# A change to a kernel

A Trainium2 kernel in raw Bass. Each change is traced through the code before it is run; then its result is given, and at the end why.

## The inputs

From the reference program:

~~~python
D_MODEL = 1024
BATCH = 1
SEQ = 512
DEPTH = 2
GRID_W = 64
CTX_LEN = 256
HEAD_DIM = 64
GQA_Q_HEADS = 8
GQA_KV_HEADS = 2
GQA_GROUP = GQA_Q_HEADS // GQA_KV_HEADS
DIFF_HEADS = 4
DIFF_V_DIM = 2 * HEAD_DIM
CONV_CH = 512
CONV_WIDTH = 31
D_FF = -(-8 * D_MODEL // (3 * 256)) * 256
Q_BLOCK = 128
ROPE_THETA = 10000.0
EPS = 1e-6
ATTN_SCALE = HEAD_DIM ** -0.5
GQA_Q_W = GQA_Q_HEADS * HEAD_DIM
GQA_KV_W = GQA_KV_HEADS * HEAD_DIM
DIFF_QK_W = DIFF_HEADS * 2 * HEAD_DIM
DIFF_V_W = DIFF_HEADS * DIFF_V_DIM
CONV_IN_W = 2 * CONV_CH
IN_WIDTHS = (GQA_Q_W, GQA_KV_W, GQA_KV_W, DIFF_QK_W, DIFF_QK_W, DIFF_V_W, CONV_IN_W)
D_IN = sum(IN_WIDTHS)
IN_OFFSETS = tuple(int(v) for v in np.cumsum(IN_WIDTHS)[:-1])
N_BRANCH = 3
kernel_name = "hybrid_gqa_diffattn_conformer_prefix_dit"
~~~

The reference program's inputs, by name, type and shape:

~~~text
x: float32 [1, 512, 1024]
c: float32 [1, 1024]
ctx: float32 [1, 256, 1024]
c_ctx: float32 [1024]
w_mod: float32 [2, 1024, 6144]
b_mod: float32 [2, 6144]
g_norm1: float32 [2, 1024]
w_in: float32 [2, 1024, 3328]
w_gate: float32 [2, 1024, 3072]
b_gate: float32 [2, 3072]
g_q_gqa: float32 [2, 64]
g_k_gqa: float32 [2, 64]
g_q_diff: float32 [2, 64]
g_k_diff: float32 [2, 64]
lambda_q1: float32 [2, 64]
lambda_k1: float32 [2, 64]
lambda_q2: float32 [2, 64]
lambda_k2: float32 [2, 64]
g_subln: float32 [2, 128]
w_dw: float32 [2, 31, 512]
b_dw: float32 [2, 512]
g_conv_ln: float32 [2, 512]
b_conv_ln: float32 [2, 512]
w_a: float32 [2, 512, 1024]
w_b: float32 [2, 512, 1024]
w_c: float32 [2, 512, 1024]
w_out: float32 [2, 1024, 1024]
g_norm2: float32 [2, 1024]
w_ffn_in: float32 [2, 1024, 5632]
w_ffn_out: float32 [2, 2816, 1024]
~~~

## The kernel

This version passes the check below. Parts that the changes do not touch are left out, as marked.

~~~python
from contextlib import ExitStack, contextmanager
import math
import numpy as np
import concourse.bass as bass
from concourse import mybir
F32 = mybir.dt.float32
F32R = mybir.dt.float32r
ALU = mybir.AluOpType
ACT = mybir.ActivationFunctionType
AX_X = mybir.AxisListType.X
P = 128
D = 1024
# ... lines 13 to 15 left out
TOK = LAT + CTX
# ... lines 17 to 21 left out
CC = CONV_CH // P
# ... lines 23 to 28 left out
FILL = {
    (0, "gate"): [8, 4, 4, 8, 4, 4, 8, 4, 4, 8, 4, 4],
    (1, "gate"): [4, 4, 4, 4, 4, 4, 4, 4],
# ... lines 32 to 37 left out
SECOND = [[1, 3, 3, 1, 1, 3, 3, 1, 2, 3, 3, 2], [1, 1, 3, 1, 1, 3, 2, 0]]
IN_TILES = 26
GROUPS = [[(0, 4), (4, 4), (8, 4), (12, 4), (16, 4), (20, 2)], [(0, 8), (8, 8), (16, 6)]]
SLOTS, STAGES = 3, 2
KEEP_BUSY = [(0, 0), (2, 5), (6, 5), (2, 4)]
OPS = ("A11", "S3", "A12", "S1", "S2", "A22", "S4")
OPERANDS = ("B11", "T3", "B21", "T1", "T2", "T4", "B22")
ROLES = "acadbcd"
VECTOR_LOWS = (0, 1, 3)
def plain(l, g):
    return 0 if l == 0 and g else GROUPS[l][g][1]
EARLY = 4
AHEAD = [(1, 2, 3), (1, 2, 3, 4)]
LIGHT = [(0, 2), (0, 0), (0, 2), (5, 0)]
HEAD_TAPS = [{7: [(0, 0), (0, 0), (0, 0), (0, 3), (0, 3), (0, 6)]},
             {4: LIGHT, 5: LIGHT, 6: LIGHT, 7: [(0, 3), (0, 3), (0, 2), (0, 4)]}]
MERGE_TAPS = [[1] * 4 + [9] * 12, [1] * 4 + [7] * 9 + [6] * 3]
MOD_GROUP = 256
MOD_GROUPS = 6 * D // MOD_GROUP
MOD_FIRST = 2 * D // MOD_GROUP
SH1, SC1, GT1, SH2, SC2, GT2 = range(6)
# ... lines 59 to 68 stand in the diff
SOON_SLOTS = [3, 4]
V_C = 0
V_BMOD = V_C + KC * 2
V_G = V_BMOD + DEPTH * 6 * KC * 2
V_BGATE = V_G + DEPTH * 2 * KC * 2
V_GQK = V_BGATE + DEPTH * 24
V_GSUB = V_GQK + DEPTH * 4
V_BDW = V_GSUB + DEPTH
V_GLN = V_BDW + DEPTH * CC
V_BLN = V_GLN + DEPTH * CC
V_LAM = V_BLN + DEPTH * CC
VECS = V_LAM + DEPTH * 4 * HEAD
K_COS, K_SIN, K_ONES, K_BLOCK, K_ID = 0, LAT, 2 * LAT, 2 * LAT + P, 2 * LAT + 2 * P
CONSTS = 2 * LAT + 3 * P
class Counts:
    def __init__(self, banks):
        self.n, self.loops, self.banks = {}, [], banks
    def at(self, name, off=0):
        v = self.n.get(name, 0) + off
        for i, per in self.loops:
            if per.get(name):
                v = i * per[name] + v
        return v
    def pair(self, name, off=0):
        return self.banks[name][self.n.get(name, 0) + off]
    def step(self, name, k=1):
        self.n[name] = self.n.get(name, 0) + k
# ... lines 96 to 103 left out
def merge_order(l):
    half = lambda q, here=True: [("mod", q, None)] if l == 0 and here else []
    order = [("gate", 0, j) for j in range(EARLY)]
    for b in range(2):
        for j in range(KC):
            here = b == 0 and j >= EARLY
            order += half(0, here) + ([("gate", b, j)] if b or j >= EARLY else [])
            order += half(1, here) + [("branch", b, j)]
    order += [("gate", 2, j) for j in AHEAD[l]] + [("gate", 2, 0)]
    for j in range(KC):
        order += ([("gate", 2, j)] if j and j not in AHEAD[l] else []) + [("branch", 2, j)]
    return order
def weight_tiles(upto=None):
    w = []
    for l in range(DEPTH):
        w += [KC * P] * 26
        if l == upto:
# ... lines 121 to 123 left out
        for g, (_, n) in enumerate(GROUPS[l]):
            w += [KC * P] * (2 * plain(l, g)) + [0] * (7 * (n - plain(l, g)) // 2) + [n * P] * KC
# ... lines 126 to 128 left out
def feature_pairs():
    out = []
    for l in range(DEPTH):
        at = len(weight_tiles(l)) + len(merge_order(l)) + KC
        for g, (k0, n) in enumerate(GROUPS[l]):
            at += 2 * plain(l, g)
            out += [(l, g, k0 + plain(l, g) + i, 2 * at + 7 * i) for i in range(n - plain(l, g))]
            at += 7 * (n - plain(l, g)) // 2 + KC
    return out
def merge_tiles(l, b, j):
    order = merge_order(l)
    last = order.index(("branch", b, j))
    first = max([i + 1 for i in range(last) if order[i][0] == "branch"], default=EARLY)
    start = len(weight_tiles(l))
    return start + first, start + last
def near_tiles(l):
    return merge_tiles(l, 0, 0)[1] + SLOTS, merge_tiles(l, 1, KC - 1)[1] + 1
# ... lines 146 to 149 left out
def build(nc, xT, vecs, consts, wdw, w_mod, w_in, w_gate, w_br, w_out, w_fi, w_fo, out):
    x_next = nc.dram_tensor("x_next", (P, KC, LAT), F32).ap()
    with ExitStack() as ctx:
# ... lines 153 to 155 left out
        def S(name):
            if name not in sems:
                sems[name] = ctx.enter_context(nc.semaphore("s_" + name))
            return sems[name]
        with nc.sbuf_tensor("UNDERF", [P, 4 * KC * TOK - 2 * MOD_FIRST * KC * P], F32), \
                nc.sbuf_tensor("FIRST", [P, 2 * MOD_FIRST, KC * P], F32) as FIRST:
            pass
        with nc.sbuf_tensor("UNDER", [P, 2 * KC * TOK], F32), nc.sbuf_tensor("SOONB", [P, 2 * KC * TOK], F32) as SOONB:
            pass
        H = sb("H", [P, 2, KC, TOK], F32R)
        RB = sb("RB", [P, 2 * KC * TOK], F32R)
        WHI = sb("WHI", [P, SLOTS, KC * P], F32R)
        WLO = sb("WLO", [P, SLOTS, KC * P], F32R)
        STG = sb("STG", [P, STAGES, KC * P], F32)
        with nc.sbuf_tensor("UNDERX", [P, 4 * TOK], F32), nc.sbuf_tensor("XP", [P, 2 * 6 * 256], F32R) as XP:
            pass
        X = sb("X", [P, KC, TOK], F32)
        M = sb("M", [P, KC * TOK], F32)
        with nc.sbuf_tensor("UT", [P, CC * UW], F32R) as UT:
            pass
        U = sb("U", [P, CC * UW], F32)
        G = sb("G", [P, TOK], F32)
# ... lines 178 to 184 left out
        SCX = sb("SCX", [P, 4 * KC + P - 4], F32R)
# ... lines 186 to 195 left out
        QB = RB[:, 0:4 * TOK].rearrange("p (b s t) -> p b s t", b=2, s=2)
        KB = RB[:, 4 * TOK:8 * TOK].rearrange("p (b s t) -> p b s t", b=2, s=2)
        VB = RB[:, 8 * TOK:12 * TOK].rearrange("p (b s k d) -> p b s k d", b=2, s=2, k=6)
        PT = RB[:, 12 * TOK:16 * TOK].rearrange("p (s k q) -> p s k q", s=2, k=6)
        PTS = [[PT[:, s] for s in range(2)],
# ... lines 201 to 203 left out
        VGM = RB[:, 8 * TOK:10 * TOK].rearrange("p (k m c) -> p k m c", k=6, m=2)
# ... lines 205 to 209 left out
        MM = M[:, 0:KC * TOK].rearrange("p (k t) -> p k t", k=KC)
# ... lines 211 to 216 left out
        SCW = v4(K, K_COS, KC, 32)
# ... lines 218 to 234 left out
        aux = [ps("aux0", 512), ps("aux1", 512)]
# ... lines 236 to 238 left out
        def ranges(l, wide):
            if l == 0:
                return [(0, 384), (384, 384)]
            return [(0, LAT), (LAT, CTX)] if wide else [(0, LAT)]
# ... lines 243 to 254 left out
        kind_of = lambda j: "gqa" if j < 4 else "diff" if j < HEADS else "gate"
# ... lines 256 to 259 left out
        def next_tiles(l, j):
            wide, slim = ranges(l, True), ranges(l, False)
            if j == HEADS:
                return [(f"m{i}", slim) for i in range(EARLY)]
            return ([("q", slim), ("a", slim)] if j < 4 else
                    [("k", wide), ("q", slim), ("v", wide), ("g", slim)])
        def slot_steps(l, j):
            return SECOND[l] if j == 1 else FILL[l, kind_of(j)]
        def slot_ends(l, j):
            fill, done, out, total = slot_steps(l, j), 0, [], OPENING[l] if j == 1 else 0
            ends = [(name, r, r == len(rngs) - 1) for name, rngs in next_tiles(l, j) for r in range(len(rngs))]
# ... lines 271 to 297 left out
        def raw_steps():
            out = []
            for g in range(len(GROUPS[0])):
                out += [("up", (g, f), RAW_UP[f]) for f in range(plain(0, g))]
                out += [("pair", (g, i), n) for i, n in enumerate(RAW_PAIR[g])]
                out += [("down", (g, j), RAW_DOWN[g][j]) for j in range(KC)]
# ... lines 304 to 323 left out
        def down_banks(g, j):
            kind = "acc" if j % 2 else "aux"
            return [(kind, *banks[kind][at[("down", g, j), i]], at[("down", g, j), i]) for i in range(nr(0))]
# ... lines 327 to 352 left out
        at = {}
        half_end = []
# ... lines 355 to 359 left out
        first_pair = [min([p for p, q in enumerate(pair_list) if q[0] == l], default=None) for l in range(DEPTH)]
        def pairs_of(l, g):
            return [p for p, q in enumerate(pair_list) if q[:2] == (l, g)]
# ... lines 363 to 367 left out
        def half_slot(t, x):
            return t[:, x // 2 % SLOTS, x % 2 * 512:x % 2 * 512 + 512]
        def turn_of(p):
            return 1 - (p - pairs_of(*pair_list[p][0:2])[0]) % 2
# ... lines 372 to 381 left out
        BANK = {"a": sco[0][:, 0:512], "b": sco[0][:, 512:1024], "c": sco[1][:, 0:512], "d": sco[1][:, 512:1024]}
        HALF = TOK // 2
        BR4 = RB[:, 0:8 * TOK].rearrange("p (s k t) -> p s k t", s=2, k=4)
# ... lines 385 to 406 left out
        def _(sp):
            c = Counts(banks)
            def tile(src, n):
                t = c.at("tile")
                i = load_no[t]
                s = i % STAGES
                for h, (a, w) in enumerate(halves(n)):
                    if i >= STAGES:
                        before = loads[i - STAGES]
                        sp.wait_ge(S("w_split"), made(before, h))
                        if h == 0 and tile_width[before] < tile_width[t]:
                            sp.wait_ge(S("w_split"), made(before, 1))
                    sp.dma_start(STG[:, s, a:a + w], src[:, a:a + w]).then_inc(S(f"w_load{s}_{h}"), 16)
                c.step("tile")
# ... lines 421 to 447 left out
            def pair_load(p):
                l, g, f, _ = pair_list[p]
                before = [v for v in range(p) if turn_of(v) == turn_of(p)]
                for n in range(4):
                    if n == 0 and before:
                        lows_made(before[-1])
                    if turn_of(p) == 0 and p == pairs_of(l, g)[1]:
                        t = next(v for v in reversed(loads) if v < c.at("tile") and load_no[v] % STAGES == n // 2)
                        sp.wait_ge(S("w_split"), made(t, 1))
                    elif n == 0 and turn_of(p) and not before:
# ... lines 458 to 460 left out
            def raws_for(*step, upto=RAWS):
                if step[0] == 0:
                    for i in list(raws(*step))[c.at("raw") - raws(*step).start:upto]:
                        raw(i)
                        c.step("raw")
# ... lines 466 to 479 left out
            for l in range(DEPTH):
# ... lines 481 to 492 left out
                for kind, b, j in merge_order(l):
# ... lines 494 to 496 left out
                    elif kind == "gate":
# ... lines 498 to 515 left out
                    else:
                        sp.dma_start(X[:, ks, 0:LAT], x_next[:, ks, :]).then_inc(S(f"x_back{j}"), 16)
                for g, (k0, n) in enumerate(GROUPS[l]):
                    for f in range(plain(l, g)):
                        for s in range(2):
                            tile(w_fi[l, f * 2 + (2 * k0 + s)], KC * P)
                            if l == 0 and (f, s) == (2, 1):
                                raws_for(l, "up", g, 1, upto=2)
                            elif l == 0 and (f, s) == (3, 0):
                                raws_for(l, "up", g, 1)
                            elif l == 0 and (f, s) == (3, 1):
                                raws_for(l, "up", g, 2, upto=1)
                    pairs, after = pairs_of(l, g), pairs_of(l, g + 1)
                    for i, p in enumerate(pairs[2:]):
                        pair_load(p)
                        raws_for(l, "pair", g, 1 + i)
                    c.step("tile", 7 * len(pairs) // 2)
                    for j in range(KC):
                        if j < STAGES and pairs:
                            lows_made(pairs[-1])
                        if j == 3 and after:
                            pair_load(after[0])
                        tile(w_fo[l, j][:, k0 * P:(k0 + n) * P], n * P)
                        if (l, g) == (0, 0) and j < 3:
                            raws_for(l, "up", g, 2, upto=3 + j)
                        if l == 0 and j == 1 and len(pairs) == 4:
                            raws_for(l, "pair", g, 3)
                        if l == 0 and j >= 2:
                            raws_for(l, "down", g, j - 2)
                    if l == 0:
                        raws_for(l, "down", g, KC - 2)
                        raws_for(l, "down", g, KC - 1)
                    if after:
                        pair_load(after[1])
                        raws_for(l, "pair", g + 1, 0)
                        if len(after) == 2:
                            raws_for(l, "pair", g + 1, 1)
                if l == 0:
                    low, value = low_ready(len(pair_list) - 1, OPS.index("S2"))
                    sp.wait_ge(S(low), value)
                    sp.wait_ge(S("s_add"), 4 * len(pair_list))
                    sp.dma_start(K[:, 0:K_ONES], consts[:, 0:K_ONES]).then_inc(S("angles"), 16)
            for j in range(KC):
                sp.wait_ge(S("x_out"), j + 1)
                sp.dma_start(out[:, j, :], X[:, j, 0:LAT]).then_inc(S("stored"), 16)
            sp.wait_ge(S("stored"), 16 * KC)
        @block.gpsimd
        def _(pool):
            c = Counts(banks)
            def split(n):
                t = c.at("tile")
                s, g = t % SLOTS, load_no[t] % STAGES
                for h, (a, w) in enumerate(halves(n)):
                    pool.wait_ge(S("w_hi"), 2 * t + h + 1)
                    nc.gpsimd.tensor_tensor(WLO[:, s, a:a + w], STG[:, g, a:a + w], WHI[:, s, a:a + w].bitcast(F32),
                                            ALU.subtract).then_inc(S("w_split"), 1)
                c.step("tile")
            def pair_split(p):
                for i, name in enumerate(OPS):
                    if i in VECTOR_LOWS:
                        continue
                    x = pair_list[p][3] + i
                    pool.wait_ge(S("w_hi"), x + 1)
                    nc.gpsimd.tensor_tensor(half_slot(WLO, x), pair_store(p, RAW_PLACE[name]), half_slot(WHI, x).bitcast(F32),
# ... lines 580 to 587 left out
            def attention(l):
                items = attention_items(l)
                for _ in range(len(weight_tiles(l)) - 26 + 4 + SLOTS - c.at("tile")):
# ... lines 591 to 609 left out
            for l in range(DEPTH):
                for t in range(4 + SLOTS if l == 0 else 4):
# ... lines 612 to 620 left out
                for kind, _, _ in merge_order(l)[c.at("tile") - len(weight_tiles(l)):]:
                    if lo <= c.at("tile") < hi:
                        c.step("tile")
                        continue
# ... lines 625 to 630 left out
                for g, (k0, n) in enumerate(GROUPS[l]):
                    for f in range(plain(l, g)):
                        for s in range(2):
                            split(KC * P)
                    for p in pairs_of(l, g):
                        pair_split(p)
                    c.step("tile", 7 * len(pairs_of(l, g)) // 2)
# ... lines 638 to 640 left out
        def _(pe):
# ... lines 642 to 652 left out
            def close_acc(mm, b):
                mm.then_inc(S("acc_full"), 1)
# ... lines 655 to 657 left out
            def open_aux(more=0):
                b = c.at("aux", more) % 2
                n = opened["aux"][b]
                opened["aux"][b] = n + 1
                pe.wait_ge(S(f"aux_free{b}"), n + 1)
                return aux[b]
            def close_aux(mm):
                mm.then_inc(S("aux_full"), 1)
                b = c.at("aux") % 2
                banks["aux"].append((b, opened["aux"][b] - 1))
                c.step("aux")
# ... lines 669 to 672 left out
            def product(dst, lh, ll, rh, rl, first, last, again=False):
                nc.tensor.matmul(dst, lh, rh, start=first, stop=False, skip_group_check=again)
                nc.tensor.matmul(dst, lh, rl, start=False, stop=False, skip_group_check=again)
                return nc.tensor.matmul(dst, ll, rh, start=False, stop=last, skip_group_check=again)
            def wait_half(h):
                pe.wait_ge(S("w_split"), made(c.at("tile"), h))
            def feature_pair(p):
                l, g, f, x = pair_list[p]
                w = HALF
                for i in range(7):
                    if i == 0 and p:
                        pe.wait_ge(S("mix_read"), mix_read(p - 1, "g"))
                    elif i == 1 and p:
                        pe.wait_ge(S("mix_made"), mix_made(p - 1, "c21"))
                    elif i == 2:
                        pe.wait_ge(S("mix_read"), mix_read(p, "y"))
                    elif i == 3 and p:
                        pe.wait_ge(S("mix_made"), mix_made(p - 1, "c12"))
                    elif i == 4 and p:
                        pe.wait_ge(S("mix_made"), mix_made(p - 1, "u"))
                    elif i == 5:
                        pe.wait_ge(S("mix_read"), mix_read(p, "z"))
                    elif i == 6:
                        pe.wait_ge(S("mix_made"), mix_made(p, "v"))
                    name = OPERANDS[i]
                    if p == pairs_of(l, g)[0] and i in (0, 1, 3, 4):
                        pe.wait_ge(S("col_sum"), sum(v < (g, 0) for v in TURN_DOWN))
# ... lines 700 to 703 left out
                    hi_, lo_ = half_slot(WHI, x + i), half_slot(WLO, x + i)
                    first = i in (0, 1, 3, 4)
                    for k in range(4):
                        mm = product(BANK[ROLES[i]][:, 0:w], hi_[:, k * P:(k + 1) * P], lo_[:, k * P:(k + 1) * P],
                                     operand(name, 0)[:, k, :], operand(name, 1)[:, k, :], first and k == 0, k == 3, not first)
                    mm.then_inc(S("mix_full"), 1)
                    half_end.append(("mix_full", 7 * p + i + 1))
            def tile(kn, moving, rngs, ready=None, again=None, between=None, name=None, where=None, gate=False):
                s = c.at("tile") % SLOTS
                where = where or (len(rngs) - 1, kn // 2)
                for n, (a, w) in enumerate(rngs):
                    dst = open_aux() if gate else open_acc()
                    for k in range(kn):
                        if n == 0 and k in (0, kn // 2):
                            wait_half(k // (kn // 2))
                        if ready and n == 0:
                            pe.wait_ge(S(ready[0]), ready[1] + k + 1)
                        if again and n == 1:
                            pe.wait_ge(S(again[0]), again[1] + k + 1)
                        if between and (n, k) == where:
                            between()
                        mm = product(dst[:, 0:w], WHI[:, s, k * P:(k + 1) * P], WLO[:, s, k * P:(k + 1) * P],
                                     moving(0, k)[:, a:a + w], moving(1, k)[:, a:a + w], k == 0, k == kn - 1)
                    at[name, n] = c.at("aux" if gate else "acc")
                    if gate:
                        close_aux(mm)
                    else:
# ... lines 731 to 736 stand in the diff
                odsts = [open_aux(n) for n in range(len(others))]
                keep_busy(dsts[0], busy)
                for step in range(KC + lag):
                    for run, group in ahead.get(step, ()):
                        run(group)
                    for n, k in enumerate((step, step - lag)):
                        if not 0 <= k < KC:
                            continue
                        if k in (0, KC // 2):
                            pe.wait_ge(S("w_split"), made(t + n, k // (KC // 2)))
                        if n == 0:
                            pe.wait_ge(S(sem), ready + k + 1)
                        s = (t + n) % SLOTS
                        for i, (dst, (a, w)) in enumerate(zip(odsts, others) if n else zip(dsts, rngs)):
                            mm = product(dst[:, 0:w], WHI[:, s, k * P:(k + 1) * P], WLO[:, s, k * P:(k + 1) * P],
                                         H[:, 0, k, a:a + w], H[:, 1, k, a:a + w], k == 0, k == KC - 1)
                            if k == KC - 1 and n == 0:
                                at[name, i] = c.at("acc")
                                close_acc(mm, acc.index(dst))
                            elif k == KC - 1:
                                at[other, i] = c.at("aux")
                                close_aux(mm)
                half_end.extend([("acc_full", c.at("acc") + 1)] * 2)
                half_end.extend([("aux_full", c.at("aux"))] * 2)
# ... lines 761 to 765 left out
            def gate_tile(l, b, j, between=None, where=None):
                tile(KC, normed, ranges(l, False), between=between, where=where, name=(l, b, j, "gate"), gate=True)
            def branch_tile(l, b, j, between=None):
                tile(CC, lambda s, k: PAIR[:, HOME[4 * (b % 2) + k], s, :], ranges(l, False), name=(l, b, j, "br"),
                     ready=("bsplit", 8 * l + 4 * b) if b < 2 else ("c_split", CC * l), between=between)
# ... lines 771 to 773 left out
            def turn_pending():
                while c.at("turn") < c.at("mod"):
# ... lines 776 to 783 left out
            def tile_chunks(name, rngs):
                s = c.at("tile") % SLOTS
                for n, (a, w) in enumerate(rngs):
                    dst = open_acc()
                    for k in range(KC):
                        if n == 0 and k in (0, KC // 2):
                            wait_half(k // (KC // 2))
                        mm = product(dst[:, 0:w], WHI[:, s, k * P:(k + 1) * P], WLO[:, s, k * P:(k + 1) * P],
                                     H[:, 0, k, a:a + w], H[:, 1, k, a:a + w], k == 0, k == KC - 1)
                        if k == KC - 1:
                            at[name, n] = c.at("acc")
                            close_acc(mm, acc.index(dst))
                            if n == len(rngs) - 1:
                                half_end.extend([("acc_full", c.at("acc") + 1)] * 2)
                                c.step("tile")
                        yield
            def mod_half(q):
# ... lines 801 to 803 left out
                s = c.at("tile") % SLOTS
                row = 512 * (g % 2)
                for k in range(4):
                    if k % 2 == 0:
                        wait_half(k // 2)
                    for w in (WHI, WLO):
                        mm = nc.tensor.matmul(sco[0][:, row:row + MOD_GROUP], SCX[:, 4 * (4 * q + k):4 * (4 * q + k) + P],
                                              w[:, s, k * MOD_GROUP:(k + 1) * MOD_GROUP],
                                              start=(q == k == 0 and w is WHI), stop=(q == 1 and k == 3 and w is WLO))
                mm.then_inc(S("mod_full"), 1)
                mod_halves.step("mod")
                half_end.extend([("mod_full", mod_halves.at("mod") + 1)] * 2)
                c.step("tile")
                c.step("mod", q)
            def turn_mod():
                g = c.at("turn")
                c.step("turn")
# ... lines 821 to 826 left out
            def turn_soon(n):
                pe.wait_ge(S("soon_w"), 2 * KC * (n + 1))
                if n == 0:
                    pe.wait_ge(S("mod_sum"), 1 + c.at("turn"))
# ... lines 831 to 836 left out
            def turn_cols(n, behind=None):
                pe.wait_ge(S("gv"), 2 * KC * (n + 1))
                if n:
                    pe.wait_ge(S("col_sum"), n)
                if behind is not None:
                    pe.wait_ge(S("mix_made"), mix_made(behind, "c12"))
                    pe.wait_ge(S("mix_read"), mix_read(behind, "g"))
                for s in range(STREAMS[n]):
                    for k in range(KC):
                        t = nc.tensor.transpose(sco[s][:, k * P:(k + 1) * P], GV[n][s][:, k * P:(k + 1) * P], IDENT)
                t.then_inc(S("col_full"), 1)
            def head_sums(p, n, name, uses, kind="acc"):
                pe.wait_ge(S("xsw"), squared(name[0], name[2], name[1], n))
                for i, (a, w) in enumerate(sum_parts(n)):
                    at[name, i] = c.at("aux")
                    close_aux(nc.tensor.matmul(open_aux()[:, 0:w], BLOCK, XS[:, p, a:a + w], start=True, stop=True))
            def turn_v(name, uses):
                wait_free("acc", *uses)
                for i in range(2):
                    dst = open_aux()
# ... lines 857 to 859 left out
                    close_aux(t)
            def scores(l, g, j, q, k0):
# ... lines 862 to 865 left out
                for a, w, o in ([(0, LAT, 0), (LAT, CTX, LAT)] if k0 == 0 else [(LAT, CTX, 0)]):
                    for n, (x, y) in enumerate(((0, 0), (0, 1), (1, 0))):
                        for m in range(2):
                            h = slice(m * HEAD, m * HEAD + HEAD)
                            mm = nc.tensor.matmul(sco[m][:, o:o + w], QB[h, j % 2, x, q:q + P], KB[h, kv, y, a:a + w],
                                                  start=n == 0, stop=n == 2)
                            if n == 2 and (k0 or a):
                                mm.then_inc(S(f"scored{m}"), 1)
                c.step("sc")
            def turn_probs(name, slot, k0, ready):
                c.step(ready)
                pe.wait_ge(S(ready), c.at(ready))
                ks = list(range(k0, 6))
                for i, part in enumerate([ks[0:3], ks[3:6]] if k0 == 0 else [ks]):
                    dst = open_aux()
# ... lines 881 to 883 left out
                    close_aux(t)
            def weigh(name, j, g, k0, turned):
# ... lines 886 to 888 left out
                for k in range(k0, 6):
                    mm = product(dst[:, 0:256], VB[:, kv, 0, k, :], VB[:, kv, 1, k, :],
                                 PTS[0][0][:, k, :], PTS[0][1][:, k, :], k == k0, k == 5)
                at[name] = c.at("acc")
                close_acc(mm, acc.index(dst))
            def weigh_map(l, g, k0, m):
                wait_free("aux", *(at[(l, e, m), p] for e in (g - 1, g) for p in range(2 if k0 == 0 else 1)))
                dst = open_acc()
                for k in range(k0, 6):
                    for s in range(2):
                        mm = nc.tensor.matmul(dst[:, 0:256], VGM[:, k, m, :], PTS[m][s][:, k, :],
                                              start=(k == k0 and s == 0), stop=(k == 5 and s == 1))
                at[l, g, "o", m] = c.at("acc")
                close_acc(mm, acc.index(dst))
            def sub_sums(name, use):
                wait_free("acc", use)
                at[name] = c.at("aux")
                close_aux(nc.tensor.matmul(open_aux()[:, 0:256], ONES, OSQ, start=True, stop=True))
            def attention(l):
# ... lines 908 to 910 left out
                def project(j):
                    for t, rngs in next_tiles(l, j):
                        yield from tile_chunks((l, j, t), rngs)
# ... lines 914 to 960 left out
            def norm(l, k, n):
# ... lines 962 to 968 left out
                dsts = [open_aux(i) for i in range(2)]
                keep_busy(dsts[1], KEEP_BUSY[2 * l + k][0])
                pe.wait_ge(S("nadd"), c.at("nadd"))
                for dst, (a, w, _) in zip(dsts, norm_parts(n)):
                    nc.tensor.matmul(dst[:, 0:w], ONES, MM[:, 0, a:a + w], start=True, stop=False)
                pe.wait_ge(S("nsq"), c.at("nsq"))
                for i, (dst, (a, w, _)) in enumerate(zip(dsts, norm_parts(n))):
                    at["sums", l, k, i] = c.at("aux")
                    close_aux(nc.tensor.matmul(dst[:, 0:w], ONES, MM[:, KC - 1, a:a + w], start=False, stop=True))
            def first_rows(n):
# ... lines 979 to 981 left out
                for k in range(KC):
                    q = slice(32 * (k % 4), 32 * (k % 4) + 32)
                    mm = nc.tensor.matmul(sco[0][q, 512 * (n % 2):512 * (n % 2) + MOD_GROUP], SCW[:, k, :],
                                          FIRST[:, 2 * n + k // 4, k % 4 * MOD_GROUP:(k % 4 + 1) * MOD_GROUP],
                                          start=k < 4, stop=k >= 4)
                mm.then_inc(S("f_full"), 1)
            def first_turn(n):
# ... lines 989 to 991 left out
                for k in range(2):
                    mm = nc.tensor.matmul(sco[1][:, 512 * (n % 2) + 2 * k:512 * (n % 2) + 2 * k + 2],
                                          FROW[n % 2][:, k * P:(k + 1) * P], SEL, start=True, stop=True)
                mm.then_inc(S("f_turned"), 1)
# ... lines 996 to 1012 left out
            for l in range(DEPTH):
                if l:
                    norm(l, 0, TOK)
                wide, slim = ranges(l, True), ranges(l, False)
                n = n_tok(l)
                uses = lambda t, rngs: [at[(l, 0, t), r] for r in range(len(rngs))]
                if paired(l, 0):
                    tile_pair(wide, slim, 2 * KC * l, (l, 0, "k"), (l, 0, "q"),
# ... lines 1021 to 1023 left out
                    tile(KC, normed, wide, name=(l, 0, "v"), where=(0, KC // 2),
                         between=lambda: head_sums(1, TOK, (l, 0, "ks"), uses("k", wide)))
                    head_sums(0, n, (l, 0, "qs"), uses("q", slim), "aux")
                else:
                    tile(KC, normed, wide, ready=("h_ready", 2 * KC * l), name=(l, 0, "k"))
                    tile(KC, normed, slim, name=(l, 0, "q"), between=lambda: head_sums(1, TOK, (l, 0, "ks"), uses("k", wide)))
                    tile(KC, normed, wide, name=(l, 0, "v"), between=lambda: head_sums(0, n, (l, 0, "qs"), uses("q", slim)))
                tile(KC, normed, slim, name=(l, 0, "a"), between=lambda: turn_v((l, 0, "vt"), uses("v", wide)))
                attention(l)
                half = lambda q, here=True: mod_half(q) if l == 0 and here else None
                for b in range(2):
                    for j in range(KC):
# ... lines 1036 to 1040 left out
                        at["turned", l, b, j] = c.at("turn")
                        branch_tile(l, b, j)
                if l == 0:
                    turn_pending()
                    at["turned", l, "mean"] = at["turned", l, "root"] = c.at("turn")
# ... lines 1046 to 1050 left out
                else:
                    at["turned", l, "mean"] = at["turned", l, "root"] = c.at("turn")
# ... lines 1053 to 1055 left out
                    gate_tile(l, 2, 3, between=lambda: conv_sums(l, 1), where=(0, 6))
                    gate_tile(l, 2, 4)
                gate_tile(l, 2, 0, between=turn_pending)
                for j in range(KC):
                    if j and j not in AHEAD[l]:
                        gate_tile(l, 2, j, between=turn_pending)
                    at["turned", l, 2, j] = c.at("turn")
                    branch_tile(l, 2, j, turn_pending)
                turn_pending()
                at["merged", l] = dict(c.n)
                tile_pair(slim, slim, KC * l, (l, "out", 0), (l, "out", 1), "msplit", 3)
                for j in range(2, KC):
                    if l == 0 and j in (3, 7):
                        turn_soon(j // 4)
                    tile(KC, normed, slim)
                norm(l, 1, n)
                for g, (k0, m) in enumerate(GROUPS[l]):
                    for f in range(plain(l, g)):
                        if (g, f) == (0, 0):
                            tile_pair(slim, slim, 2 * KC * l + KC, (l, "up", 0), (l, "up", 1),
                                      busy=KEEP_BUSY[2 * l + 1][1])
                            continue
                        for s in range(2):
                            if l:
                                tile(KC, normed, slim)
                            else:
                                tile(KC, normed, slim, name=(l, "up", 2 * f + s), gate=s == 1)
                    for p in pairs_of(l, g):
# ... lines 1084 to 1096 stand in the diff
        def _(act):
            c = Counts(banks)
            split = Counts(banks)
            def wait_acc():
                b, n = c.pair("acc")
                act.wait_ge(S("acc_full"), c.at("acc") + 2)
                c.step("acc")
                return b
            def wait_aux():
                b, n = c.pair("aux")
                act.wait_ge(S("aux_full"), c.at("aux") + 1)
                c.step("aux")
                return b
            def settle():
                act.sem_inc(S("act_turn"), 1)
            def hi():
                if split.at("half") < 2 * len(tile_width):
                    hi_half()
                    hi_half()
            def hi_half():
                x = split.at("half")
                t, h = divmod(x, 2)
                if x >= 2 * SLOTS:
                    name, value = half_end[x - 2 * SLOTS]
                    if h == 0 or (name, value) != half_end[x - 2 * SLOTS - 1]:
                        act.wait_ge(S(name), value)
                if tile_width[t]:
                    s, i = t % SLOTS, load_no[t]
                    a, w = halves(tile_width[t])[h]
                    act.wait_ge(S(f"w_load{i % STAGES}_{h}"), i // STAGES * 16 + 16)
                    nc.scalar.activation(WHI[:, s, a:a + w], STG[:, i % STAGES, a:a + w], ACT.Copy).then_inc(S("w_hi"), 1)
                else:
# ... lines 1129 to 1134 left out
                    nc.scalar.activation(half_slot(WHI, x), pair_store(p, RAW_PLACE[name]), ACT.Copy).then_inc(S("w_hi"), 1)
# ... lines 1136 to 1140 left out
            def mid_half_hi(p, j):
# ... lines 1142 to 1144 left out
                fn(BR4[:, 0, f - GROUPS[l][g][0], w * j:w * j + w], mix("AB"[j]), ACT.Copy, sem="mix_high")
# ... lines 1146 to 1149 left out
            def feature_pairs_out(ps):
                for p in ps:
                    l, _, _, x = pair_list[p]
                    w = HALF
                    for i in range(7):
# ... lines 1155 to 1161 left out
                        elif i == 1:
# ... lines 1163 to 1167 left out
                        elif i == 2:
# ... lines 1169 to 1186 left out
            def take_aux(use):
                act.wait_ge(S("aux_full"), use + 1)
# ... lines 1189 to 1265 left out
            def attention(l):
# ... lines 1267 to 1274 left out
                def slot(j, s, later=False):
                    if j == HEADS:
                        rngs = dict(next_tiles(l, j))
                        for t, r, done in slot_ends(l, j)[s]:
                            a, w = rngs[t][r]
# ... lines 1280 to 1293 left out
                    rngs = dict(next_tiles(l, j))
                    for t, r, done in ends[s]:
                        a, w = rngs[t][r]
# ... lines 1297 to 1299 left out
                        elif t == "k":
# ... lines 1301 to 1303 left out
                        elif t == "v":
                            evac_copy(XS[:, 1, a:a + w], u, w)
                        elif t == "a":
# ... lines 1307 to 1323 left out
                for g, (j, i, q, k0) in enumerate(items):
# ... lines 1325 to 1348 left out
                    elif i % 2:
# ... lines 1350 to 1390 left out
            def gate(l, b, j):
                for r, (a, w) in enumerate(ranges(l, False)):
# ... lines 1393 to 1395 left out
                    bank = take_aux(at[(l, b, j, "gate"), r])
# ... lines 1397 to 1400 left out
            def gate_ahead(l, j, r):
                a, w = ranges(l, False)[r]
                evac_gate(l, 2, j, at[(l, 2, j, "gate"), r], ahead_store(l, j, a, w), a, w)
# ... lines 1404 to 1506 left out
            for l in range(DEPTH):
                wide, slim = ranges(l, True), ranges(l, False)
# ... lines 1509 to 1515 left out
                for r, (a, w) in enumerate(slim):
# ... lines 1517 to 1526 left out
                for r, (a, w) in enumerate(slim):
# ... lines 1528 to 1532 left out
                for b in range(2):
                    for j in range(KC):
# ... lines 1535 to 1537 left out
                        if b or j >= EARLY:
                            hi()
                            gate(l, b, j)
# ... lines 1541 to 1553 left out
                slim = ranges(l, False)
                if l == 0:
                    hi()
                    for r in range(len(slim)):
# ... lines 1558 to 1562 left out
                    for r in range(len(slim)):
# ... lines 1564 to 1589 left out
                bank, before = banks["aux"][at[(l, 2, AHEAD[l][-1], "gate"), nr(l) - 1]]
                act.wait_ge(S(f"aux_free{bank}"), before + 2)
                fn(ahead_all(l), ahead_all(l), ACT.Sigmoid, sem="presig2")
                gate(l, 2, 0)
                for j in range(KC):
                    if j and j not in AHEAD[l]:
                        hi()
                        gate(l, 2, j)
# ... lines 1598 to 1606 left out
                for j in range(KC):
# ... lines 1608 to 1610 left out
                    elif j:
# ... lines 1612 to 1615 left out
                for g, (k0, m) in enumerate(GROUPS[l]):
                    for f in range(plain(l, g)):
                        hi()
                        for i, (a, w) in enumerate(slim):
# ... lines 1620 to 1624 left out
                        for i, (a, w) in enumerate(slim):
                            if l == 0 or (g, f) == (0, 0):
                                bb, m_ = banks["aux"][at[(l, "up", 2 * f + 1), i]]
# ... lines 1628 to 1632 left out
                            fn((BR if l else BR4)[:, 0, f, a:a + w], T[:, a:a + w], ACT.Copy, sem="midh")
                        if (l, g, f) == (0, 0, 0):
                            block_hi("T1", "T3", "T2")
                        if (l, g, f) == (0, 0, plain(0, 0) - 1):
                            block_hi("T4")
                    feature_pairs_out(pairs_of(l, g))
# ... lines 1639 to 1641 left out
                    for j in range(KC):
                        hi()
                        if squares and j == 1:
                            act.wait_ge(S("gv"), 2 * RAWS)
# ... lines 1646 to 1652 left out
        def _(dve):
# ... lines 1654 to 1778 left out
            def attention(l):
# ... lines 1780 to 1803 left out
                for g, (j, i, q, k0) in enumerate(items):
# ... lines 1805 to 1814 left out
                    elif after:
# ... lines 1816 to 1965 left out
            def residual(l, j, rngs, part, paired=False, down=None):
                for i, (a, w) in enumerate(rngs):
                    if down is not None and j % 2 == 0:
                        _, b, _, u = down_banks(down, j)[i]
                        dve.wait_ge(S("aux_full"), u + 1)
                    elif paired:
                        u = at[(l, "out", 1), i]
                        dve.wait_ge(S("aux_full"), u + 1)
# ... lines 1974 to 1976 left out
                    kind, src = ("aux", aux[b]) if paired or down is not None and j % 2 == 0 else ("acc", acc[b])
# ... lines 1978 to 1982 left out
            def weight_sum(p, name):
# ... lines 1984 to 1991 left out
                elif name in ("S1", "S2") and p:
                    low, value = low_ready(p - 1, OPS.index(name))
                    dve.wait_ge(S(low), value)
                elif name == "S1":
# ... lines 1996 to 2000 left out
            def weight_low(p, i):
                x = pair_list[p][3] + i
                dve.wait_ge(S("w_hi"), x + 1)
                tt(half_slot(WLO, x), pair_store(p, RAW_PLACE[OPS[i]]), half_slot(WHI, x).bitcast(F32), ALU.subtract).then_inc(S("s_low"), 1)
# ... lines 2005 to 2015 left out
            def mid_half_lo(p, j):
# ... lines 2017 to 2020 left out
                tt(BR4[:, 1, k, w * j:w * j + w], mix("AB"[j]), BR4[:, 0, k, w * j:w * j + w].bitcast(F32),
                   ALU.subtract).then_inc(S("mid_chunks" if j else "mid_half"), 1)
                c.step("mid_chunks" if j else "mid_half")
# ... lines 2024 to 2078 left out
            for name in ("madd", "mod_sum", "mid_chunks", "mid_half"):
# ... lines 2080 to 2110 left out
            for l in range(DEPTH):
                wide, slim = ranges(l, True), ranges(l, False)
# ... lines 2113 to 2123 left out
                rope(0, [at[(l, 0, "q"), r] for r in range(len(slim))], "aux" if paired(l, 0) else "acc")
# ... lines 2125 to 2128 left out
                def merge(b, j):
                    for r, (a, w) in enumerate(slim):
                        u = at[(l, b, j, "br"), r]
                        bank, before = banks["acc"][u]
                        gate = G[:, a:a + w]
                        if b == 0 and j < EARLY:
                            gate = MM[:, 4 + j, a:a + w]
                            dve.wait_ge(S("presig"), EARLY * l + j + 1)
                        elif b == 2 and j in AHEAD[l]:
                            gate = ahead_store(l, j, a, w)
                            dve.wait_ge(S("presig2"), l + 1)
                        else:
                            gb, gn = banks["aux"][at[(l, b, j, "gate"), r]]
                            dve.wait_ge(S(f"aux_free{gb}"), gn + 2)
                        dve.wait_ge(S("acc_full"), u + 2)
                        if b == 0:
                            tt(MM[:, j, a:a + w], gate, acc[bank][:, 0:w], ALU.mult).then_inc(S(f"acc_free{bank}"), 1)
                        else:
                            dve.wait_ge(S("madd"), c.at("madd") + 1)
                            tt(T[:, a:a + w], gate, acc[bank][:, 0:w], ALU.mult).then_inc(S(f"acc_free{bank}"), 1)
# ... lines 2149 to 2151 left out
                def mod_groups(upto):
                    while c.at("mod") < upto:
# ... lines 2154 to 2158 left out
                def weights_lo(upto):
                    while near[0] < min(upto, near[1]):
                        t = near[0]
                        s, g = t % SLOTS, load_no[t] % STAGES
                        for h, (a, w) in enumerate(halves(tile_width[t])):
                            dve.wait_ge(S("w_hi"), 2 * t + h + 1)
                            tt(WLO[:, s, a:a + w], STG[:, g, a:a + w], WHI[:, s, a:a + w].bitcast(F32), ALU.subtract).then_inc(S("w_split"), 1)
# ... lines 2166 to 2168 left out
                for b in range(2):
                    for j in range(KC):
                        start, end = merge_tiles(l, b, j)
                        mod_groups(at["turned", l, b, j])
                        if end - start == 3:
                            weights_lo(start + SLOTS + 1)
                        conv_taps(l, MERGE_TAPS[l][KC * b + j])
                        weights_lo(end + SLOTS)
# ... lines 2177 to 2179 left out
                        weights_lo(end + SLOTS + 1)
# ... lines 2181 to 2228 left out
                    merge(2, j)
                    for i in {4: (0, 1, 2), 5: (3, 4, 5), 6: (6, 7)}.get(j, ()) if l == 0 else ():
                        weigh_soon(i)
                mod_groups(at["merged", l]["turn"])
                for k in range(4 if l else 1, KC):
                    merged_lo(k)
                c.n.update((k, at["merged", l][k]) for k in ("acc", "aux"))
                for j in range(KC):
                    dve.wait_ge(S(f"x_back{j // 2}"), 16 * (l + 1))
                    residual(l, j, slim, GT1, paired=j == 1)
                    if j:
                        add_square(j - 1, n)
                    if l == 0 and j in (3, 7):
                        soon_sum(j // 4)
                    for i in {1: (8, 9), 2: (10, 11), 3: (12,), 4: (13, 14), 5: (15,)}.get(j, ()) if l == 0 else ():
                        weigh_soon(i)
                all_evacuated()
                norm(l, 1, n)
                if l == 0:
                    block_sums(l, "T1", "T3")
# ... lines 2249 to 2257 stand in the diff
                                b_ = banks["aux"][u][0]
                                dve.wait_ge(S("aux_full"), u + 1)
                                dve.wait_ge(S(name), c.at(name) + 1)
                                tt(T[:, a:a + w], G[:, a:a + w], aux[b_][:, 0:w], ALU.mult).then_inc(S(f"aux_free{b_}"), 1)
                            else:
                                wait_read(dve, c, "acc", nr(l))
# ... lines 2264 to 2269 stand in the diff
                            ins = tt(mid[:, 1, f, a:a + w], T[:, a:a + w], mid[:, 0, f, a:a + w].bitcast(F32), ALU.subtract)
                            ins.then_inc(S(name), 1)
                            c.step(name)
                        if (l, g, f) == (0, 0, 0):
                            block_sums(l, "T2", "T4")
                            block_lows("T1", "T3", "T2")
                        for i in raws(l, "up", g, f) if l == 0 else ():
                            weigh_raw(i)
                        if (l, g, f) == (0, 0, plain(0, 0) - 1):
                            block_lows("T4")
                    feature_pairs_out(pairs_of(l, g))
                    if l == g == 0:
                        col_sum(0)
                    if g == 0:
                        dve.wait_ge(S("col_sum"), 7 if l else 1)
                    for j in range(KC):
                        if l == 0 and TURN_DOWN.get((g, j)):
                            col_sum(TURN_DOWN[g, j])
                        residual(l, j, slim, GT2, down=None if l else g)
                        for i in raws(l, "down", g, j) if l == 0 else ():
                            weigh_raw(i)
                        ahead = pairs_of(l, g + 1)[0:1] if j >= 5 else []
                        for p in ahead:
# ... lines 2293 to 2295 left out
                            elif j == 6:
# ... lines 2297 to 2303 left out
                        if l == DEPTH - 1 and g == len(GROUPS[l]) - 1:
                            for back in range(1, len(slim) + 1):
# ... lines 2306 to 2371 left out
~~~

## The check

Each version is built for the chip and then run in the instruction-level simulator with its race detector on. The run must end, and the outputs must be finite and agree with the reference within bounds. A version can fail by a data race, a semaphore race, a deadlock, NaN or inf, wrong values, a read of memory that it has not written, or a refusal by the build. The simulator fills memory that was never written with NaN and refuses most reads of bytes that still belong to an earlier tile. The race detector takes semaphore waits and drains, with what follows from them, as order. Queue order serves between TensorE's matmuls and transposes, except in the row-tile case below; on another engine it does not order a compute instruction's write after an earlier compute instruction's read, whatever the distance. It also counts as data races, when nothing orders them, two engines on one PSUM bank and 32-partition quadrant, reads included; two matmuls from different row tiles of one tiling mode into one bank and quadrant; and two Pool instructions in which different Q7 cores both read or both write the same 16 partitions, the cores being counted from each operand's start partition. A wait on an engine's compute instruction covers its earlier compute instructions. Most reads of SBUF or PSUM bytes last written under another tensor's name are refused, padding included.

## Change 1, to the kernel above

~~~diff
--- before.py
+++ after.py
@@ -59,10 +59,10 @@
 LATER = [(0, GT2), (1, SH1), (1, SC1), (1, GT1), (1, SH2), (1, SC2), (1, GT2)]
 STREAMS = [2, 2, 2, 1, 1, 1, 1]
 RAWS = len(LATER) * KC
-RAW_UP = [0, 3, 5, 0]
+RAW_UP = [0, 3, 4, 1]
 RAW_PAIR = [[], [1, 1, 1, 1], [1, 1, 1, 1], [2, 2, 2, 1], [2, 1, 2, 1], [1, 0]]
 RAW_DOWN = [[0, 1, 1, 1, 1, 0, 0, 0], [0, 0, 1, 1, 1, 1, 0, 0], [0, 0, 1, 1, 1, 1, 1, 0], [1] * 7 + [0], [1] * 6 + [0, 0], [0] * 8]
-TURN_DOWN = {(0, 0): 0, (1, 2): 1, (2, 2): 2, (3, 0): 3, (3, 6): 4, (4, 0): 5, (5, 0): 6}
+TURN_DOWN = {(0, 1): 0, (1, 2): 1, (2, 2): 2, (3, 0): 3, (3, 6): 4, (4, 0): 5, (5, 0): 6}
 TURNED_BEFORE = [0, 1, 2, 3, 3, 4, 5]
 RAW_SLOTS = 2
 SOON = [SH2, SC2]
@@ -731,6 +731,24 @@
                         close_acc(mm, acc.index(dst))
                 half_end.extend([("aux_full", c.at("aux")) if gate else ("acc_full", c.at("acc") + 1)] * 2)
                 c.step("tile")
+            def first_down(m, k0, name, between=None):
+                s = c.at("tile") % SLOTS
+                rngs = ranges(0, False)
+                dsts = [open_aux(n) for n in range(2)]
+                for k in range(m):
+                    if k in (0, m // 2):
+                        wait_half(k // (m // 2))
+                    if between and k == m - 1:
+                        between()
+                    for n, (dst, (a, w)) in enumerate(zip(dsts, rngs)):
+                        pe.wait_ge(S(("mid_half", "mid_chunks")[n]), 1 + k0 + k + 1)
+                        mm = product(dst[:, 0:w], WHI[:, s, k * P:(k + 1) * P], WLO[:, s, k * P:(k + 1) * P],
+                                     BR4[:, 0, k, a:a + w], BR4[:, 1, k, a:a + w], k == 0, k == m - 1)
+                        if k == m - 1:
+                            at[name, n] = c.at("aux")
+                            close_aux(mm)
+                half_end.extend([("aux_full", c.at("aux"))] * 2)
+                c.step("tile")
             def tile_pair(rngs, others, ready, name, other, sem="h_ready", lag=0, ahead={}, busy=0):
                 t = c.at("tile")
                 dsts = [open_acc() for _ in rngs]
@@ -1084,13 +1102,17 @@
                         feature_pair(p)
                     c.step("tile", 7 * len(pairs_of(l, g)) // 2)
                     for j in range(KC):
+                        turn = None
                         if l == 0 and (g, j) in TURN_DOWN:
                             if g == 0:
                                 pe.wait_ge(S("soon_sum"), len(SOON))
-                            turn_cols(TURN_DOWN[g, j], max(pairs_of(l, g), default=None))
-                        if l == 0:
-                            tile(m, lambda s, k: BR4[:, s, k, :], slim, ready=("mid_half", 1 + k0) if j == 0 else None,
-                                 again=("mid_chunks", 1 + k0) if j == 0 else None, name=("down", g, j), gate=j % 2 == 0)
+                            turn = lambda: turn_cols(TURN_DOWN[g, j], max(pairs_of(l, g), default=None))
+                        if l == j == 0:
+                            first_down(m, k0, ("down", g, j), turn)
+                        elif l == 0:
+                            if turn:
+                                turn()
+                            tile(m, lambda s, k: BR4[:, s, k, :], slim, name=("down", g, j), gate=j % 2 == 0)
                         else:
                             tile(m, mid, slim, ready=("mid_chunks", 1 + FC * l + k0) if j == 0 else None)
         @block.scalar
@@ -2249,9 +2271,12 @@
                 for g, (k0, m) in enumerate(GROUPS[l]):
                     for f in range(plain(l, g)):
                         c.step("acc", nr(l))
-                        for i, (a, w) in enumerate(slim):
-                            name = "mid_chunks" if i == len(slim) - 1 else "mid_half"
-                            if l == 0 or (g, f) == (0, 0):
+                        last_plain = l == 0 and f == plain(0, 0) - 1
+                        for i, (a, w) in [*enumerate(slim), *([(2, slim[0]), (3, slim[1])] if last_plain else ())]:
+                            name = "mid_chunks" if l or i % 2 else "mid_half"
+                            if i >= 2:
+                                pass
+                            elif l == 0 or (g, f) == (0, 0):
                                 b_, before = banks["acc"][at[(l, "up", 2 * f), i]]
                                 dve.wait_ge(S(f"acc_free{b_}"), before + 2)
                                 u = at[(l, "up", 2 * f + 1), i]
@@ -2264,6 +2289,8 @@
                                 b_ = wait_acc()
                                 dve.wait_ge(S(name), c.at(name) + 1)
                                 tt(T[:, a:a + w], G[:, a:a + w], acc[b_][:, 0:w], ALU.mult).then_inc(S(f"acc_free{b_}"), 1)
+                            if last_plain and i < 2:
+                                continue
                             c.step("midh")
                             dve.wait_ge(S("midh"), c.at("midh"))
                             mid = BR if l else BR4
~~~

### Trace

1. Hunks in order.
- Constants: `RAW_UP` goes from `[0, 3, 5, 0]` to `[0, 3, 4, 1]`. One raw item moves from plain feature 2 to plain feature 3. `TURN_DOWN` moves key `(0, 0)` to `(0, 1)`, value 0.
- PE: new `first_down`, using both aux PSUM banks, one WHI/WLO slot, `BR4`, and waits on `mid_half`, `mid_chunks` and `w_split`.
- PE down loop: j == 0 of layer 0 goes to `first_down`. The turn becomes a lambda run before the last k for j == 0, and before `tile` otherwise.
- DVE, two hunks: for the last plain feature of layer 0 both multiplications are issued first and both low splits after, with indices 2 and 3 standing for ranges 0 and 1.

2. Raw numbering. `raw_steps` gives `("up", (g, f), RAW_UP[f])` for f in `range(plain(0, g))`, and `plain(0, 0)` is 4. Before: f=1 holds raws 0..2, f=2 holds 3..7, f=3 none. After: f=1 holds 0..2, f=2 holds 3..6, f=3 holds 7. The total before the down steps remains 8, so `("down", (0, 1))` is still raw 8. `STREAMS[0]` is 2 and `turn_cols(0)` waits for `gv` >= 16, that is 8 raws at two increments each, as the total of the up steps suggests.

3. Turn moved to (0, 1): can DVE and PE block each other? DVE runs `if l == g == 0: col_sum(0)` before its j loop, and `TURN_DOWN.get((0, 1))` is 0, hence falsy, so it is not repeated. PE issues down tile 0 into aux banks already freed in the up phase, then turns. `first_down` needs only `mid_half` and `mid_chunks`, which DVE makes before `col_sum(0)`. DVE's residual 0 comes after `col_sum(0)`, and PE reaches the turn without needing that residual. The order itself has no cycle, provided `gv` reaches 16.

4. `first_down` counts. For g=0, k0=0, m=4: k=0 waits for 2, k=1 for 3, k=2 for 4, k=3 for 5. The old form, with `ready` = 1 + k0 and `+ k + 1`, gives the same numbers. Halves are awaited at k=0 and k=2. For m=2 (group 5) they are awaited at k=0 and k=1. The two dsts use `open_aux(0)` and `open_aux(1)`, separate banks by parity, and each `close_aux` records its own bank before stepping. Accumulation groups interleave between different banks, so one group's start flag clears nothing of the other's; the Trainium skill's PSUM page limits that clearing to one bank. `half_end` gets two entries naming the last close, which is later than every read of the slot. Clean.

5. DVE reorder at f=3: i=0 multiplies into `T[0:384]`, i=1 into `T[384:768]`, each waiting for the previous split of its own range through `S(name)`. Names are `mid_half` for even i and `mid_chunks` for odd i, and indices 2 and 3 keep the parity. `midh` is stepped twice, in the order in which ACT issues its copies. ACT's copies need only the multiplications, which now precede both splits. No circular wait shows, and the split waits for `midh` before reading `mid[:, 0]`.

6. Turn inside `first_down` at (3, 0), (4, 0), (5, 0): `turn_cols` waits for `gv`, earlier `col_sum`, and the mixing of the last pair. Both aux banks are held open then, but the transposes target `sco`, and DVE's `col_sum` precedes residual 0 of that group. No wait there needs the open aux banks closed, as far as printed lines show.

7. Who loads raw 7? DVE consumes through `for i in raws(l, "up", g, f) if l == 0 else (): weigh_raw(i)`, so at f=3 it now calls `weigh_raw(7)`. SP loads are explicit per step: `raws_for(l, "up", g, 1, upto=2)`, `raws_for(l, "up", g, 1)`, `raws_for(l, "up", g, 2, upto=1)`, then for j < 3 `raws_for(l, "up", g, 2, upto=3 + j)`. No printed call names `"up", g, 3`, and the diff leaves SP untouched.

8. Run by hand. `raws_for` takes `list(raws(*step))[c.at("raw") - raws(*step).start:upto]`.
- (2,1): [0:2] gives raws 0, 1. (3,0): [2:] gives raw 2. (3,1): [3-3:1] gives raw 3.
- j=0: list [3,4,5,6], slice [1:3] gives 4, 5. j=1: slice [3:4] gives 6. j=2: slice [4:5] is empty; formerly the fifth element, raw 7, was here. Counter stays 7.
- j=2 then `"down", 0, 0`: empty list.
- j=3, `"down", 0, 1`: range(8, 9), start 8, slice [7-8:] = [-1:] gives raw 8. Counter 8.
- j=4: range(9, 10), slice [-1:] gives raw 9.
Raw 7 is never loaded. The counter is one short from then on, and later steps of two items, as in `RAW_PAIR[3] = [2, 2, 2, 1]`, take [-1:] and lose another item each.

9. Could a later load satisfy `weigh_raw(7)` instead? `RAW_SLOTS = 2`, so raw 9 would share raw 7's slot. The bodies of `raw` and `weigh_raw` are left out. A loader with two slots must hold raw 9 until raw 7's consumer is done, and that consumer waits for raw 7's load. DVE then stands in f=3 after its splits, `gv` stops at 14, PE stops in `turn_cols(0)` at `pe.wait_ge(S("gv"), 16)`, `col_full` never comes, and residual 0 is never issued. SP later stops on weight stages or on raw 9. Even with a looser slot rule, the number of loads falls below the number of weighings, so a late wait for load counts, or ACT's `gv` >= `2 * RAWS`, stays unmet.

10. Is some hidden call covering f=3? The SP sections for the up, pair and down phases are printed whole; the omitted lines lie in the definitions and ahead of those phases. In layer 0 they precede the f=1 loads, and an earlier load of raw 7 would break the counter there.

11. Weighing. The new product order, banks and splits hold. The fault is the unfed raw 7: DVE needs a load that SP never issues. A hang is forecast. Stale raw data giving wrong values would come only if the hidden slot waits were looser.

Verdict before the run: it deadlocks (chance of passing: 6 in 100).

### Result

The version deadlocked.

~~~text
DeadlockException: Deadlock detected!
simulate(): machine quiescent with 51 timeline(s) still parked — deadlock:
  core 0 I-1964: parked on SemWait { wait: SyncWait { sync_type: semaphore, id: 155, ant_name: Some("s_w_hi"), wait_mode: sem_ge_imm, wait_value: Some(203), wait_reg: None }, receive_overhead_ns: 35 }
  core 0 I-19860: parked on SemWait { wait: SyncWait { sync_type: semaphore, id: 109, ant_name: Some("s_w_load1_0"), wait_mode: sem_ge_imm, wait_value: Some(816), wait_reg: None }, receive_overhead_ns: 8 }
[cut]
~~~

## Trying a fix

Steps 7 and 8 found it: raw 7 has no load. `s_w_hi` 203 and `s_w_load1_0` 816 both concern tile 101, `("down", 0, 3)`, so SP stopped before that load, likely in `pair_load(after[0])`. The third call must name plain feature 3.

~~~diff
--- before.py
+++ after.py
@@ -538,5 +538,5 @@
                         tile(w_fo[l, j][:, k0 * P:(k0 + n) * P], n * P)
                         if (l, g) == (0, 0) and j < 3:
-                            raws_for(l, "up", g, 2, upto=3 + j)
+                            raws_for(l, "up", g, 2 + j // 2, upto=3 + j)
                         if l == 0 and j == 1 and len(pairs) == 4:
                             raws_for(l, "pair", g, 3)
~~~

At j = 0 and 1 the call still names feature 2 and takes raws 4, 5 and 6. At j = 2 it names feature 3 and takes raw 7 from slice [0:5], so the counter is 8 before `"down"` steps and before `pair_load`. Raw 7 keeps its old place among the loads and is weighed later than before. The left-out waits of `raw` and `pair_load`, and races in `first_down` that the hang hid, remain the risk. Chance of passing: 87 in 100.

The patched version passed the check.

The pass confirms that the missing load of raw 7 was the fault. The patch cures it: SP issues that load at j = 2, in its old place, and no overlap or part of the change is given up. Left unproven are the guess that SP stopped in `pair_load(after[0])`, whose waits are left out, and the behaviour on a chip, where the patched version was not run.

## Why change 1 failed

The rule is in the code: SP must issue one load for every raw that DVE weighs, and both sides pick raws by step. Before the change, feature 2 held raws 3 to 7, so the slice [4:5] at j = 2 took raw 7. The fifth item, which that hand-written bound counted on, is what the new `RAW_UP` moved away. A chip would hang too: the missing load is absent from the program, and the waits are real semaphore waits (not run).

The trace in hindsight. Step 8 decided it: the slice at j=2 is empty and raw 7 is never loaded.

Two side claims are false. Step 8, "later steps of two items ... lose another item each": only the first of them, `RAW_PAIR[3][0]`, would lose one. The counter is then two short, and [-2:] takes both items. Step 9, "SP later stops on weight stages or on raw 9": the splitter's wait is for tile 101, so tiles 99 and 100 are already split and stages do not hold SP. It stops before tile 101's load, ahead of raw 8.

Step 9's `gv` total of 14 and its slot rule rested on left-out bodies, as did step 2's two increments per raw. The result settles the hang against stale data. The patched version keeps `first_down` and the reordered splits, and its pass bears out what steps 4 and 5 conclude about them. Step 3's "needs only `mid_half` and `mid_chunks`" is too narrow: `first_down` also waits for `aux_free` in `open_aux` and for `w_split` in `wait_half`. Neither closes a cycle.

To carry over. When a schedule table moves an item to another step, check that every engine walking that table names the new step. Recompute any hand-written `upto` slice on the loading side against the new step lengths.
